# A change to a kernel

A Trainium2 kernel in raw Bass. Each change is traced through the code before it is run; then its result is given, and at the end why.

## The inputs

From the reference program:

~~~python
D_MODEL = 1024
BATCH = 1
SEQ = 256
DEPTH = 2
CHUNK = 64
EPS = 1e-6
ROPE_BASE = 10000.0
RET_HEADS = 4
RET_DIM = 128
RET_VDIM = 128
ATT_HEADS = 8
ATT_DIM = 64
ATT_LEFT_CHUNKS = 8
REL_CLIP = 128
REL_SIZE = CHUNK - 1 + REL_CLIP + 1
SB_HEADS = 16
SB_DIM = 64
SB_BLOCK = 128
N_EXPERTS = 16
N_GROUPS = 4
TOP_K = 2
D_EXPERT = 512
N_EVEN = (DEPTH + 1) // 2
N_ODD = DEPTH // 2
RET_W = RET_HEADS * RET_DIM
RET_VW = RET_HEADS * RET_VDIM
ATT_W = ATT_HEADS * ATT_DIM
EVEN_IN = 2 * RET_W + 2 * RET_VW + 3 * ATT_W
EVEN_MIX = RET_VW + ATT_W
EVEN_SPLITS = (RET_W, 2 * RET_W, 2 * RET_W + RET_VW, 2 * RET_W + 2 * RET_VW,
               2 * RET_W + 2 * RET_VW + ATT_W, 2 * RET_W + 2 * RET_VW + 2 * ATT_W)
SB_W = SB_HEADS * SB_DIM
ODD_IN = 3 * SB_W
HEAD_DIM = 64
ROPE_DIM = HEAD_DIM // 4
ROPE_THETA = 500000.0
Q_BLOCK = 128
FOX_HEADS = D_MODEL // (2 * HEAD_DIM)
NSA_HEADS = D_MODEL // (2 * HEAD_DIM)
NSA_KV_GROUPS = 2
NSA_HPG = NSA_HEADS // NSA_KV_GROUPS
def setup_inputs(seed=0):
    out = dict(first_inputs(seed))
    for name, value in second_inputs(seed + 1).items():
        if name != "x":
            out[name + "_2"] = value
    return out
def setup_inputs(seed=0):
    import zlib
    import numpy as np
    out = dict(_drawn_inputs(seed))
    spreads = {}
    factors = {'att_q_norm_g': 8.0,
     'att_k_norm_g': 3.837,
     'ev_cmp_pos_k_2': 29.431,
     'ev_cmp_pos_v_2': 4.089,
     'od_lambda_2': 8.0,
     'od_subln_g_2': 64.0,
     'att_rel_bias': 3.241}
    for name, (base, spread) in spreads.items():
        noise = np.random.default_rng([zlib.crc32(name.encode()), seed]).standard_normal(out[name].shape)
        drawn = base * np.exp(spread * noise) if base else spread * noise
        out[name] = __import__('jax').numpy.asarray(drawn.astype(out[name].dtype))
    for name, factor in factors.items():
        out[name] = (out[name] * factor).astype(out[name].dtype)
    return out
~~~

## The kernel

This version passes the check below. Parts that the changes do not touch are left out, as marked.

~~~python
import concourse.bass as bass
from concourse import mybir
from contextlib import ExitStack
import numpy as np
F32 = mybir.dt.float32
F32R = mybir.dt.float32r
I32 = mybir.dt.int32
ALU = mybir.AluOpType
ACT = mybir.ActivationFunctionType
AX = mybir.AxisListType
S, D = 256, 1024
TB = S // 128
# ... lines 13 to 15 left out
ATT_HEADS = 8
HD = 64
# ... lines 18 to 26 left out
NEG = -1.0e30
# ... lines 28 to 34 left out
MEM_ORDER = [("k", 0), ("v", 0), ("v", 1), ("k", 1)]
# ... lines 36 to 39 left out
    def __init__(self, sem, at=0):
        self.sem, self.at, self.n = sem, at, 0
    def up(self):
        self.n += 1
        return self.sem, 1
    def now(self):
        return self.sem, self.at + self.n
class Plan:
# ... lines 48 to 69 left out
    def tiles_of(self, count, **kind):
        return [self.tile(**kind) for _ in range(count)]
# ... lines 72 to 80 left out
    def turn(self, name, items):
        self.turns[name] = (self.n_turns, items)
        self.n_turns += items
# ... lines 84 to 159 left out
def build(nc, a, out):
# ... lines 161 to 163 left out
    with ctx:
# ... lines 165 to 179 left out
        QK = sb("qk_features", [128, 16, S])
# ... lines 181 to 186 left out
        CS = sb("constants", [128, a["consts"].shape[1]])
# ... lines 188 to 198 left out
        ST = sb("small", [128, 320])
# ... lines 200 to 210 left out
        SHIFT = sb("row_shifts", [128, 8])
        SUMS = sb("row_sums", [128, 8])
# ... lines 213 to 220 left out
        before = CS[:, 128:256]
        strict = CS[:, 128:512]
        upto = CS[:, 512:640]
        after = CS[:, 640:768]
        iota = CS[:, 768:896]
        causal = [CS[:, 1152:1280], CS[:, 1024:1280]]
# ... lines 227 to 235 left out
        bias = AUX[:, :].rearrange("p (h n) -> p h n", h=ATT_HEADS)
        HT = QK[:, 0:8, :]
        IN_HIGH, IN_LOW = [nc.alloc_sbuf_tensor_at(f"chunks_in_{name}", [128, SPLITS, TILE], F32, offset=places[name])
                           for name in ("weights_high", "weights_low")]
        EARLY = QK[:, 8:9, :].rearrange("p a b -> p (a b)")[:, 0:256]
# ... lines 241 to 245 left out
        PS = ctx.enter_context(nc.psum_tensor("banks", [128, 8, 512], F32))
        B = [PS[:, i, :] for i in range(8)]
# ... lines 248 to 271 left out
        vec_done, act_done = sem("vec_done"), sem("act_done")
# ... lines 273 to 275 left out
        scores_ready, shifted, probs_ready = sem("scores_ready"), sem("scores_shifted"), sem("probs_ready")
        probs_scaled, probs_turned = sem("probs_scaled"), sem("probs_transposed")
        probs_copied = [sem("probs_copied_by_act"), sem("probs_copied_by_dve")]
        values_ready, out_high, out_split = sem("weighted_values"), sem("attention_out_high"), sem("attention_out_split")
        diff_scores, diff_shifted, diff_probs = sem("diff_scores"), sem("diff_shifted"), sem("diff_probs")
        diff_joined, diff_turned, diff_copied = sem("diff_joined"), sem("diff_transposed"), sem("diff_copied")
# ... lines 282 to 293 left out
        cmp_pe, cmp_act, cmp_dve = sem("compress_pe"), sem("compress_act"), sem("compress_dve")
# ... lines 295 to 313 left out
        QF = QK[:, :, :].rearrange("p a b -> p (a b)")
# ... lines 315 to 349 left out
        AHEAD = {"a0": (4, 5), "b0": (0, 1, 12)}
# ... lines 351 to 366 left out
        CT, VC, VB, KC = TAIL[:, 0:256], TAIL[:, 256:384], TAIL[:, 384:896], TAIL[:, 896:926]
        KD4 = NB[:, :, 512:1024].rearrange("p t (x n) -> p t x n", x=4)
        XS = [NB[:, i, 0:496].rearrange("p (k n) -> p k n", k=16) for i in range(2)]
        CP = NB[:, 0, 512:768].rearrange("p (t n) -> p t n", t=TB)
        PCT = TAIL[:, 926:1182]
        possel = AUX[:, 0:2048].rearrange("p (h n) -> p h n", h=8)
        negsel = AUX[:, 2048:3072].rearrange("p (h n) -> p h n", h=8)
        GT = ST[:, 264:312].rearrange("p (t n) -> p t n", t=TB)
        DIAG = PR[:, 6144:6400].rearrange("p (t n) -> p t n", t=TB)
        JUNK = [PR[:, 2048 + 512 * i:2560 + 512 * i] for i in range(4)]
        class Pairs:
            def __init__(self, name, P=None):
                self.name, self.wide = name, name[:2] == "ca"
                self.keys = [256, 256] if self.wide else [128, 256]
                self.width = sum(self.keys)
                self.first, self.first_out, count, self.out_banks = {
# ... lines 383 to 388 stand in the diff
            def item(self, i, P):
                name = self.name
                kind, p, b = name[:2], i, 0
                if name == "b0" and i >= 4:
                    kind, p, b = "nsa", (i - 4) // 2, (i - 4) % 2
                elif name == "b0":
                    kind = "fox"
                d = dict(kind=kind, p=p, b=b, out=p, k=p, opens=True, closes=True, heads=[])
                if kind == "a0":
                    d["k"] = 4 + p
                if kind == "nsa":
                    d.update(out=4 + p, k=4 + p, opens=b == 0, closes=b == 1)
                for e in range(2):
                    h, rows = 2 * p + e, slice(HD * e, HD * (e + 1))
                    own = slice(HD * e, HD * e + 8)
                    scores = []
                    for tb in range(TB):
                        here, n = slice(tb * 128, (tb + 1) * 128), self.keys[tb]
                        if kind == "a0":
                            one = [(QK[rows, 8 + p, here], QK[rows, 12 + p, 0:n])]
                        elif kind == "ca":
                            one = [(QK[rows, p, here], MK[int(name[2])][rows, p, :])]
                        elif kind == "fox":
                            one = [(QK[rows, p, here], QK[rows, 4 + p, 0:n]), (CT[own, here], possel[own, h, 0:n]),
                                   (negsel[own, h, :], CT[own, 0:n])]
                        else:
                            one = [(QK[rows, 8 + p, here], QK[rows, 12 + 2 * b + h // 4, 0:n])]
                        scores.append(one)
                    if kind == "a0":
                        masks = [bias[:, h, 0:128], bias[:, h, 128:384]]
                        v = [P[:, jb, 3072 + HD * h:3072 + HD * (h + 1)] for jb in range(TB)]
                    elif kind == "ca":
                        masks = [nomask, nomask]
                        v = [MV[int(name[2])][:, jb, HD * h:HD * (h + 1)] for jb in range(TB)]
                    else:
                        masks = causal
                        at = 1024 + HD * h if kind == "fox" else (2440, 2696)[b] + HD * (h // 4)
                        v = [P[:, jb, at:at + HD] for jb in range(TB)]
                    d["heads"].append(dict(scores=scores, masks=masks, v=v))
                return d
            def scores_bank(self, t, e):
                return B[2 * (t % self.score_sets) + e]
            def score_cols(self, tb):
                at = sum(self.keys[:tb])
                return slice(at, at + self.keys[tb])
            def probs(self, t, e):
                at = (2 * (t % 2) + e) * self.width
                return SCRF[:, at:at + self.width]
# ... lines 437 to 445 left out
        PAIR_OUTS = {"a0": 4, "b0": 12, "ca0": 14, "ca1": 16}
        def small(ap, t):
            return ap[:, 4 * (t % 2):4 * (t % 2) + 4]
        def recips(t):
            return RC[:, 4 * (t % 4):4 * (t % 4) + 4]
        def diff_probs_at(t, i):
            at = (2 * (t % 2) + i) * 384
            return SCRF[:, at:at + 384]
# ... lines 454 to 459 left out
        def _(eng):
# ... lines 461 to 496 left out
            def mem():
                kind, l = MEM_ORDER[loaded_mems[0]]
                load(st["mem"][loaded_mems[0]], cols(a[{"k": "ca_wk_2", "v": "ca_wv_2"}[kind]][l], 0, MEM_W), KD)
# ... lines 500 to 504 left out
            def expert_source(l, kind, group, e, half):
                w = a[mats[kind]][l].rearrange("(g e) (k p) n -> g e p k n", e=PER_GROUP, p=128)
                steps = 2 if kind == "d" else 4
                return w[group, e, :, half * steps:(half + 1) * steps, :]
            def expert_slot(ap, kind):
                return ap.rearrange("p (k n) -> p k n", k=2 if kind == "d" else 4)
            def experts(l):
# ... lines 512 to 518 left out
                with eng.Fori(0, PASSES) as g:
                    for i, (kind, e) in enumerate(PASS_ORDER):
                        for half in range(2):
                            n = base + 2 * i + half
                            src = expert_source(l, kind, g, e, half)
                            for x in range(2):
                                eng.wait_ge(split_ready, 2 * (first_split + 2 * i + half - RING) + x + 1 + g * 2 * PASS_TILES)
                                load_half(n, x, src, 2 if kind == "d" else 4)
            def overflow(l):
# ... lines 528 to 531 left out
                with eng.If(over == 1):
                    eng.wait_ge(split_ready, 2 * (tiles[base + PASSES * PASS_TILES + SPLITS - 1]["split"] + 1))
                    for i, (kind, e) in enumerate(PASS_ORDER):
                        for half in range(2):
# ... lines 536 to 538 left out
                            eng.dma_start(expert_slot(slot(n), kind), expert_source(l, kind, group, e, half))\
# ... lines 540 to 615 left out
        def _(eng):
# ... lines 617 to 634 left out
            def tokens(k, tb):
                here = slice(tb * 128, (tb + 1) * 128)
# ... lines 637 to 644 left out
            def turn(name, source, busy=()):
                first, items = turns[name]
                for i in range(items):
# ... lines 648 to 655 left out
            def turns_taken(name):
                first, items = turns[name]
                for e in range(2):
                    eng.wait_ge(turn_taken[e], (first + items) // 2)
# ... lines 660 to 718 left out
            def project(name, width=lambda j: 512, between=lambda j: None, fresh=None, halfway=lambda j: None):
                for j, (ts, qs) in enumerate(st[name]):
                    group(ts, qs, width(j), None if j else fresh, lambda: halfway(j))
                    between(j)
# ... lines 723 to 758 left out
            def mem_steps(count, halves):
                for _ in range(count):
                    m, step = divmod(mem_at[0], 2 * KD)
                    (kind, l), t = MEM_ORDER[m], st["mem"][m]
                    mem_at[0] += 1
                    i, k = divmod(step, KD)
                    if step == 0:
                        loaded(t)
                    w = slot(t).rearrange("p (k n) -> p k n", k=KD)[:, k, :]
                    here = slice(i * 128, (i + 1) * 128)
                    left, right = (w[:, here], MEM_HT[l][:, k, :]) if kind == "k" else (MEM_HT[l][:, k, here], w)
                    mm = eng.matmul(halves[i], left, right, start=k == 0, stop=k == KD - 1)
                if step == 2 * KD - 1:
                    mm.then_inc(mem_used, 1)
            normed_n = [0]
            def turn_normed(name, busy=()):
                normed_n[0] += 1
                eng.wait_ge(normed, normed_n[0])
                turn(name, lambda i, tb: NB[:, tb, i * 128:(i + 1) * 128], busy)
# ... lines 778 to 794 stand in the diff
                    if t >= 2:
                        d, u = pairs.items[t - 2], u0 + t - 2
                        if t == n + 1:
                            stay_busy(0, pairs.idle[3])
                        for e in range(2):
                            eng.wait_ge(probs_copied[e], u + 1)
                        o = pairs.out_bank(d["out"])
                        if d["opens"] and d["out"] >= nb:
                            eng.wait_ge(out_split, o0 + d["out"] - nb + 1)
                        joins = d["kind"] == "nsa"
                        if joins and d["opens"]:
                            eng.matmul(o[:, 0:S], VB[:, 128 * d["p"]:128 * (d["p"] + 1)], PCT, start=True, stop=False,
                                       skip_group_check=True)
                        for jb in range(TB):
                            to = slice(128, 256) if jb and not pairs.wide else slice(0, 256)
                            for e in range(2):
                                part = pairs.turned(t - 2, e)[:, 256 * jb:256 * jb + to.stop - to.start]
                                mm = eng.matmul(o[HD * e:HD * (e + 1), to], d["heads"][e]["v"][jb], part,
                                                start=jb == 0 and not joins, stop=jb == 1 and d["closes"],
                                                skip_group_check=True)
                        mm.then_inc(values_ready, 1)
                    if 1 <= t <= n:
                        u = u0 + t - 1
                        if t <= 5:
                            stay_busy(4, pairs.idle[min(t, 2)])
                        for e in range(2):
                            eng.wait_ge(probs_scaled, 2 * u + e + 1)
                            if t >= 2:
                                eng.wait_ge(probs_copied[e], u)
                            p = pairs.probs(t - 1, e)
# ... lines 825 to 843 stand in the diff
                    if t >= 2:
                        h = t - 2
                        eng.wait_ge(diff_copied, h + 1)
                        if h >= 2:
                            eng.wait_ge(diff_out, 2 * (h - 1))
                        o, p = B[6 + h % 2], diff_turned_at(h)
                        v = [P[:, jb, 2048 + 128 * h:2048 + 128 * (h + 1)] for jb in range(TB)]
                        eng.matmul(o[:, 0:128], p[:, 0:128], v[0], start=True, stop=True)
                        eng.matmul(o[:, 128:256], p[:, 128:256], v[0], start=True, stop=False)
                        eng.matmul(o[:, 128:256], p[:, 256:384], v[1], start=False, stop=True).then_inc(diff_values, 1)
                    if 1 <= t <= ATT_HEADS:
                        h = t - 1
                        if h >= 2:
                            eng.wait_ge(diff_copied, h - 1)
                        stay_busy(4 + h % 2, 0 if h else 9)
                        eng.wait_ge(diff_joined, 2 * (h + 1))
                        for i in range(3):
                            mm = eng.transpose(B[4 + h % 2][:, i * 128:(i + 1) * 128],
                                               diff_probs_at(h, 0)[:, i * 128:(i + 1) * 128], ident)
                        mm.then_inc(diff_turned, 1)
            def gather(G):
                eng.wait_ge(slots_chosen, G + 1)
                for h in range(2):
                    at = slice(h * 512, (h + 1) * 512)
# ... lines 868 to 884 left out
            def experts_pass(m, P, G, wait_tile, exact):
                xg = [ap.rearrange("p (k n) -> p k n", k=KD) for ap in ((XG, XG) if exact else (XGH, XGL))]
                def tile_parts(kind, e, i):
                    parts = wait_tile(2 * PLACE[kind, e] + i)
                    return [ap.rearrange("p (k n) -> p k n", k=2 if kind == "d" else 4) for ap in parts]
# ... lines 890 to 1032 left out
            def retention_scores(h):
                b, kT, qT = B[(2, 3, 0, 1)[h]], QK[:, 4 + h, :], QK[:, h, :]
# ... lines 1035 to 1067 left out
            project("even_in", fresh=by_pair, between=in_even, halfway=within_even)
# ... lines 1069 to 1090 left out
            attention(Pairs("a0", P0), in_a0)
            eng.wait_ge(mod_taken, 13)
            eng.wait_ge(out_split, PAIR_OUTS["a0"])
# ... lines 1094 to 1111 left out
            project("odd_in", fresh=by_pair, between=in_odd, halfway=within_odd)
# ... lines 1113 to 1118 left out
            def stick_scores(t, stop):
# ... lines 1120 to 1122 left out
                for to, keys, asks in ((slice(0, 256), slice(0, 128), slice(0, 256)),
                                       (slice(256, 384), slice(128, 256), slice(128, 256))):
                    for e in range(2):
                        rows = slice(HD * e, HD * (e + 1))
                        mm = eng.matmul(b[:, e, to], QK[rows, 8 + t, keys], QK[rows, t, asks], start=False,
# ... lines 1128 to 1130 left out
            for t in range(STICKS + 2):
# ... lines 1132 to 1143 left out
                if t >= 2:
# ... lines 1145 to 1150 left out
                    for e in range(2):
                        h, rows = 2 * (t - 2) + e, slice(HD * e, HD * (e + 1))
                        v = [P1[:, jb, 2048 + HD * h:2048 + HD * (h + 1)] for jb in range(TB)]
                        eng.matmul(B[6][rows, 0:256], v[0], A[:, e, 0:256], start=True, stop=False)
                        mm = eng.matmul(B[6][rows, 128:256], v[1], A[:, e, 256:384], start=False, stop=True)
# ... lines 1156 to 1184 left out
            def within_ev(j):
                if j == 4:
# ... lines 1187 to 1190 left out
                    for i, at in enumerate((2056, 2184)):
                        for r in range(2):
                            for g in range(2):
                                for tb in range(TB):
                                    mm = eng.matmul(B[i][r * HD:(r + 1) * HD, g * 128 + tb * 64:g * 128 + (tb + 1) * 64],
                                                    P2[:, tb, at + g * HD:at + (g + 1) * HD],
# ... lines 1197 to 1206 left out
            for g in range(2):
                mm = eng.matmul(B[3][0:CMP_N, g * HD:(g + 1) * HD], HC[:, 30 + 15 * g:45 + 15 * g], W2V,
                                start=True, stop=True)
            mm.then_inc(cmp_pe, 1)
            def in_b0(t):
                if t == 0:
                    eng.wait_ge(cmp_act, 2)
                    eng.wait_ge(copied["act"], chunks[st["ev_in"][-1][1][-1]]["done"])
                    eng.matmul(B[6][:, 0:128], REP[0:CMP_N, :], VC[0:CMP_N, :], start=True, stop=True).then_inc(cmp_pe, 1)
                    for par in range(2):
                        for tb in range(TB):
                            for i in range(4):
                                h, at = 2 * i + par, 128 + (tb * 4 + i) * 16
                                mm = eng.matmul(B[6 + par][:, at:at + CMP_N],
                                                QK[HD * par:HD * (par + 1), 8 + i, tb * 128:(tb + 1) * 128],
                                                KC[HD * par:HD * (par + 1), (h // 4) * 15:(h // 4) * 15 + CMP_N],
                                                start=True, stop=True)
                    mm.then_inc(cmp_pe, 1)
                if t == 1:
                    eng.wait_ge(cmp_dve, 4)
            def first_b0(t):
                if t == 3:
                    eng.wait_ge(cmp_dve, 5)
                    for tb in range(TB):
                        mm = eng.transpose(B[2 + tb][:, 384:512], CP[:, tb, :], ident)
                    mm.then_inc(cmp_pe, 1)
                if t == 5:
                    eng.wait_ge(pct_copied, 1)
            eng.wait_ge(aux_loaded, 16 * 4)
            attention(Pairs("b0", P2), in_b0, first_b0)
            eng.wait_ge(out_split, PAIR_OUTS["b0"])
            project("ev_out")
            def cross(l):
                t, qs = st[f"caq{l}"]
                mem_steps(16, [B[2 + i][:, S:2 * S] for i in range(2)])
                fresh = features_of_x(busy=0)
                split(t)
                wq = pair(t, KD)
                for i, q in enumerate(qs):
                    chunk(q, [([w[:, k, i * 128:(i + 1) * 128] for w in wq], (HH[:, k, :], HL[:, k, :]))
# ... lines 1247 to 1257 left out
            def feed_forward(l):
# ... lines 1259 to 1277 left out
                def down(wait, n, s, first, last):
# ... lines 1279 to 1281 left out
                    at = lambda k, tb: slice(k * S + tb * 128, k * S + (tb + 1) * 128)
# ... lines 1283 to 1325 left out
        def _(eng):
# ... lines 1327 to 1352 left out
            def take_turned(name, dst, affine=None, split=False):
                first, items = turns[name]
                for i in range(items):
                    x = first + i
                    if x % 2 == 0:
# ... lines 1358 to 1360 left out
                        else:
                            g, s = affine(i)
                            if s is None:
                                ins = eng.activation(dst(i), B[x % 4][:, 0:S], ACT.Copy, scale=g)
                            else:
                                ins = eng.activation(dst(i), B[x % 4][:, 0:S], ACT.Identity, scale=g, bias=s)
# ... lines 1367 to 1370 left out
            def take_features(count, gain=lambda k: 1.0, first=0):
                for k in range(count):
                    features[0] += 1
                    eng.wait_ge(feature_turned, features[0])
                    eng.activation(HH[:, k, :], B[first + k % 4][:, 0:S], ACT.Copy, scale=gain(k)).then_inc(features_high, 1)
# ... lines 1376 to 1396 left out
            def take_root(src, width, count):
                eng.activation(ROOT[:, 0:width], src[:, 0:width], ACT.Sqrt, scale=1.0 / count, bias=EPS_[:, :])\
# ... lines 1399 to 1403 left out
            def norm_x(n):
                warm(ACT.Sqrt)
                for tb in range(TB):
# ... lines 1407 to 1411 left out
                    if n:
                        eng.wait_ge(squares, sq[0])
                        eng.activation(ROOT[:, tb:tb + 1], SS[:, tb:tb + 1], ACT.Sqrt, scale=1.0 / D, bias=EPS_[:, :])\
# ... lines 1415 to 1418 left out
            def root_of(sums, part, to):
# ... lines 1420 to 1422 left out
                eng.activation(ROOT[:, to:to + 1], SS[:, sums:sums + 1], ACT.Sqrt, scale=1.0 / D,
# ... lines 1424 to 1438 left out
            def norm_whole_x(done):
                warm(ACT.Sqrt)
                for tb in range(TB):
# ... lines 1442 to 1444 left out
                    eng.activation(ROOT[:, 2 + tb:3 + tb], SS[:, 4 + tb:5 + tb], ACT.Sqrt, scale=1.0 / D, bias=EPS_[:, :])\
# ... lines 1446 to 1458 left out
            def attention(pairs, ahead=(), between=lambda t: None):
                n, u0, o0 = len(pairs.items), pairs.first, pairs.first_out
                for t in range(n + 2):
                    if t < n:
                        for e in range(2):
                            for tb in range(TB):
                                i = 2 * e + tb
                                eng.wait_ge(shifted, 4 * (u0 + t) + i + 1)
                                p = pairs.probs(t, e)[:, pairs.score_cols(tb)]
                                eng.activation(p, p, ACT.Exp, scale=-1.0, bias=small(SHIFT, t)[:, i:i + 1],
                                               accum_out=small(SUMS, t)[:, i:i + 1]).then_inc(probs_ready, 1)
                    if 1 <= t <= n:
                        u = u0 + t - 1
                        eng.wait_ge(probs_turned, 2 * u + 1)
# ... lines 1473 to 1476 left out
                    if t >= 2 and pairs.items[t - 2]["closes"]:
                        d = pairs.items[t - 2]
                        eng.wait_ge(values_ready, u0 + t - 1)
# ... lines 1480 to 1482 left out
                    between(t)
            def differences():
                n = ATT_HEADS
                for t in range(n + 3):
                    if t < n:
                        for i in range(2):
                            for tb in range(TB):
                                x = 2 * i + tb
                                eng.wait_ge(diff_shifted, 4 * t + x + 1)
                                p = diff_probs_at(t, i)[:, 128 * tb:128 + 256 * tb]
                                eng.activation(p, p, ACT.Exp, scale=-1.0, bias=small(SHIFT, t)[:, x:x + 1],
                                               accum_out=small(SUMS, t)[:, x:x + 1]).then_inc(diff_probs, 1)
                    if 1 <= t <= n:
                        h = t - 1
                        eng.wait_ge(diff_turned, h + 1)
# ... lines 1498 to 1516 left out
            def take_gathered(G, l, half):
                eng.wait_ge(gathered, G * 2 + (half + 1))
                for k in range(4 * half, 4 * half + 4):
                    eng.activation(XG[:, k * 128:(k + 1) * 128], B[4 + half][:, (k % 4) * 128:(k % 4 + 1) * 128],
                                   ACT.Identity, scale=SCL[:, 2 * l + 1, k:k + 1], bias=MOD[:, l, 24 + k:25 + k])\
                       .then_inc(xg_taken, 1)
            def high_gathered(h):
                at = slice(h * 512, (h + 1) * 512)
# ... lines 1525 to 1610 left out
            def take_mem(m, halves):
                kind, l = MEM_ORDER[m]
                eng.wait_ge(mem_used, m + 1)
                eng.activation((MK if kind == "k" else MV)[l], halves, ACT.Copy)\
# ... lines 1615 to 1637 left out
            def take_a0(x, gain=1.0):
                eng.wait_ge(a0_turned, x + 1)
                eng.activation(QK[:, 2 * x:2 * x + 2, :].rearrange("p k n -> p (k n)"), B[x % 2][:, :], ACT.Copy, scale=gain)\
                    .then_inc(a0_taken, 1)
            for j, (ts, qs) in enumerate(st["even_in"]):
# ... lines 1643 to 1645 left out
                if j == 4:
                    root(32, HD)
# ... lines 1648 to 1680 left out
            attention(Pairs("a0", P0), AHEAD["a0"], in_a0)
# ... lines 1682 to 1696 left out
            take_turned("a1qk", lambda i: QK[:, i, :], lambda i: (HD ** -0.5, None) if i < 8 else None)
            eng.preload_act_table_set("natural_log_exp_and_others")
            for t in range(STICKS + 3):
                if t < STICKS:
# ... lines 1701 to 1704 left out
                    eng.activation(g, g, ACT.Exp, scale=-1.0).then_inc(*done.up())
# ... lines 1706 to 1726 left out
            for j, (ts, qs) in enumerate(st["ev_in"]):
# ... lines 1728 to 1732 left out
                if j == 5:
                    eng.wait_ge(cmp_dve, 2)
                    eng.activation(ST[:, 60:120], ST[:, 60:120], ACT.Tanh, scale=0.7978845608028654).then_inc(cmp_act, 1)
                    take_turned("b0forget", lambda i: QK[:, i, :])
# ... lines 1737 to 1740 left out
                if j == 2:
                    eng.wait_ge(copied["act"], chunks[qs[1]]["done"])
                    eng.activation(GT, P2[:, :, 2824:2848], ACT.Sigmoid).then_inc(*told.up())
                    await_ask()
                    eng.activation(SCR[:, 1, 0:16], SCR[:, 1, 0:16], ACT.Exp, scale=-1.0).then_inc(*done.up())
                    eng.wait_ge(*done.now())
                    eng.activation(SCR[:, 1, 0:16], SCR[:, 1, 0:16], ACT.Ln, bias=1.0).then_inc(*told.up())
                if j == 3:
                    take_turned("b0sparse", lambda i: QK[:, 8 + i, :])
            eng.wait_ge(cmp_pe, 2)
            eng.activation(KC, B[2][:, 0:30], ACT.Copy).then_inc(*done.up())
            eng.activation(VC[0:CMP_N, :], B[3][0:CMP_N, 0:128], ACT.Copy).then_inc(cmp_act, 1)
            def in_b0(t):
                if t == 0:
                    eng.wait_ge(cmp_dve, 4)
                    eng.activation(CP, CP, ACT.Exp).then_inc(cmp_act, 1)
            attention(Pairs("b0", P2), AHEAD["b0"], in_b0)
            norm_project("ev_out", 12)
            def cross(l):
# ... lines 1760 to 1764 left out
                take_chunks(st[f"caq{l}"][1], lambda i: QK[:, i, :])
# ... lines 1766 to 1822 left out
            def first_od(j):
                if j in (4, 5):
                    take_turned(("b1q", "b1k")[j - 4], lambda i: QK[:, 8 * (j - 4) + i, :])
# ... lines 1826 to 1839 left out
        def _(eng):
# ... lines 1841 to 1843 left out
            def settle():
                eng.wait_ge(*vec.now())
# ... lines 1846 to 1866 left out
            def take_turned(name, dst, affine=None, split=False):
                first, items = turns[name]
                for i in range(items):
# ... lines 1870 to 1883 left out
                if split:
                    for k in range(max(0, items - 2), items, 2):
                        low_features(k, 2)
            def root(width):
                roots[0] += 1
                eng.wait_ge(root_ready, roots[0])
                eng.reciprocal(RSD[:, 0:width], ROOT[:, 0:width]).then_inc(*vec.up())
# ... lines 1891 to 1897 left out
            def norm_x():
                sqn[0] += TB
                for tb in range(TB):
                    roots[0] += 1
                    eng.wait_ge(root_ready, roots[0])
                    eng.reciprocal(RSD[:, tb:tb + 1], ROOT[:, tb:tb + 1]).then_inc(*vec.up())
# ... lines 1904 to 1906 left out
            def project(name, end=len(plan.splits), between=lambda j: None, before=lambda j: None):
                for j, (ts, _) in enumerate(st[name]):
                    before(j)
                    splits(min(end, tiles[ts[1]]["split"] + 3))
                    between(j)
# ... lines 1912 to 1936 left out
            def root_taken(at):
                roots[0] += 1
                eng.wait_ge(root_ready, roots[0])
                eng.reciprocal(RSD[:, at:at + 1], ROOT[:, at:at + 1]).then_inc(*vec.up())
# ... lines 1941 to 1944 left out
            def add_normed(gain, places, done, new=True):
                seen = set()
                for i, (bank, h, tb) in enumerate(places):
# ... lines 1948 to 1951 left out
                    to = slice(h * 512, (h + 1) * 512)
                    V(NB[:, tb, to], B[bank][:, :], GB[:, gain, to], ALU.mult).then_inc(taken, 1)
                    if tb in seen:
# ... lines 1955 to 1959 left out
                        for x in range(2):
                            to = slice(x * 512, (x + 1) * 512)
# ... lines 1962 to 1975 left out
            def norm_whole_x():
                sqn[0] += TB
                for tb in range(TB):
                    diagonal(tb)
            def add_normed_project(name, gain):
                splits(tiles[st[name][1][0][1]]["split"] + 3)
                places = [(4 + q % 4, j, tb) for j, (_, qs) in enumerate(st[name]) for tb, q in enumerate(qs)]
                add_normed(gain, places, chunks[st[name][1][1][1]]["done"])
                norm_new_x()
            def rotate(v, cos, sin, half, tmp):
                x1, x2 = v[..., 0:half], v[..., half:2 * half]
                for dst, x, f in ((tmp[0], x1, cos), (tmp[1], x2, sin), (tmp[2], x1, sin), (tmp[3], x2, cos)):
                    V(dst, x, f, ALU.mult).then_inc(*vec.up())
                settle()
                V(x1, tmp[0], tmp[1], ALU.subtract).then_inc(*vec.up())
                V(x2, tmp[2], tmp[3], ALU.add).then_inc(*vec.up())
# ... lines 1992 to 2023 stand in the diff
                        if t >= 3 or (pairs.wide and t >= 2):
                            eng.wait_ge(values_ready, u if pairs.wide else u - 1)
                        eng.tensor_copy(pairs.turned(t - 1, 1), B[5][:, 0:pairs.width]).then_inc(probs_copied[1], 1)
                    if t >= 3 and pairs.items[t - 3]["closes"]:
                        d = pairs.items[t - 3]
                        eng.wait_ge(out_high, o0 + d["out"] + 1)
                        V(HL[:, d["k"], :], pairs.out_bank(d["out"])[:, 0:S], HH[:, d["k"], :].bitcast(F32), ALU.subtract)\
                            .then_inc(out_split, 1)
                    if t in ahead:
                        splits(at_split[0] + 1)
                    between(t)
# ... lines 2035 to 2040 stand in the diff
                        eng.reciprocal(r, sums).then_inc(*vec.up())
                        settle()
                        eng.scalar_tensor_tensor(out=r[:, 2:4], in0=r[:, 2:4], scalar=LAM, in1=sums[:, 0:2], op0=ALU.mult,
                                                 op1=ALU.mult).then_inc(*vec.up())
                        settle()
                        for tb in range(TB):
# ... lines 2047 to 2063 stand in the diff
                        for tb in range(TB):
                            eng.tensor_scalar(NB[:, tb, 128 * h:128 * (h + 1)], B[6 + h % 2][:, 128 * tb:128 * (tb + 1)],
                                              r[:, tb:tb + 1], None, ALU.mult).then_inc(diff_out, 1)
            def copy_ada(j, bank):
                eng.wait_ge(ada_used, 2 * (STRIPS.index(j) + 1))
                eng.tensor_copy(ACC[j % 2], B[bank][:, :]).then_inc(ada_copied, 1)
            ada_at = [0]
            def ada_steps(count):
                for _ in range(count):
                    n, k = divmod(ada_at[0], KD)
                    ada_at[0] += 1
                    j = SUMMED[n]
                    acc, t = ACC[j % 2], tiles[st["ada"][j][k // 4]]
                    w = slot(t["n"]).rearrange("p (k n) -> p k n", k=4)[:, k % 4]
                    if k % 2 == 0:
                        eng.wait_ge(w_loaded[t["slot"]][k % 4 // 2], t["loaded"])
# ... lines 2080 to 2109 left out
            def route(l):
# ... lines 2111 to 2195 left out
                eng.reciprocal(den, den).then_inc(*vec.up())
# ... lines 2197 to 2202 left out
            def low_gathered(G):
                for h in range(2):
                    at = slice(h * 512, (h + 1) * 512)
# ... lines 2206 to 2336 left out
            def in_even(j):
# ... lines 2338 to 2340 left out
                if j == 3:
                    eng.wait_ge(more_loaded, MORE)
                    eng.tensor_scalar(AG[:, 0:1], AG[:, 0:1], HD ** -0.5, None, ALU.mult).then_inc(*vec.up())
# ... lines 2344 to 2359 left out
                if j == 4:
                    root(32)
                    eng.wait_ge(copied["act"], chunks[st["even_in"][3][1][1]]["done"])
                    for tb in range(TB):
                        q = P0[:, tb, 2048:3072].rearrange("p (h n) -> p h n", h=16)
                        ins = V(q, q, wide(RSD[:, 16 * tb:16 * tb + 16].unsqueeze(2), 128, 16, HD), ALU.mult)
# ... lines 2366 to 2394 left out
            attention(Pairs("a0", P0), AHEAD["a0"], in_a0)
# ... lines 2396 to 2413 left out
            take_turned("a1qk", lambda i: QK[:, i, :], lambda i: (HD ** -0.5, None) if i < 8 else None)
# ... lines 2415 to 2467 left out
            def rope_heads(P, at, count):
                for tb in range(TB):
                    v = P[:, tb, at:at + count * HD].rearrange("p (h n) -> p h n", h=count)
# ... lines 2471 to 2477 left out
            def in_ev(j):
# ... lines 2479 to 2488 left out
                if j == 2:
# ... lines 2490 to 2493 left out
                    for tb in range(TB):
                        for i in range(4):
                            at = (2312, 2568)[i // 2] + HD * (i % 2)
                            eng.tensor_copy(KD4[:, tb, i, :].rearrange("p (r n) -> p r n", r=2),
                                            wide(P2[:, tb, at:at + HD].unsqueeze(1), 128, 2, HD)).then_inc(*vec.up())
# ... lines 2499 to 2506 left out
                if j == 3:
                    take_turned("b0sparse", lambda i: QK[:, 8 + i, :])
# ... lines 2509 to 2535 left out
            eng.wait_ge(cmp_act, 1)
# ... lines 2537 to 2539 left out
            take_turned("b0forget", lambda i: QK[:, i, :])
            eng.memset(CP, 0.0).then_inc(*vec.up())
            def in_b0(t):
                if t == 0:
                    eng.wait_ge(cmp_pe, 4)
                    for g in range(2):
                        V(VB[:, 256 * g:256 * (g + 1)].rearrange("p (n d) -> p n d", n=4),
                          wide(B[6][:, 64 * g:64 * (g + 1)].unsqueeze(1), 128, 4, HD),
                          wide(block_mask[:, 4 * g:4 * g + 4].unsqueeze(2), 128, 4, HD), ALU.mult).then_inc(*vec.up())
                    settle()
                    for par in range(2):
                        for tb in range(TB):
                            at = 128 + 64 * tb
                            eng.scalar_tensor_tensor(
                                out=CP4[:, tb, par::2, 0:CMP_N],
                                in0=B[6 + par][:, at:at + 64].rearrange("p (h c) -> p h c", c=16)[:, :, 0:CMP_N],
                                scalar=HD ** -0.5, in1=wide(cmp_add[:, tb, 0:CMP_N].unsqueeze(1), 128, 4, CMP_N),
# ... lines 2557 to 2563 left out
                if t == 1:
                    eng.wait_ge(cmp_act, 3)
# ... lines 2566 to 2572 left out
                    eng.reciprocal(sm, sm).then_inc(*vec.up())
                    settle()
                    sm3 = sm.rearrange("p (t h) -> p t h", t=TB)
                    V(sm3, sm3, GT.rearrange("p t (h b) -> p t h b", b=3)[:, :, :, 0], ALU.mult).then_inc(*vec.up())
# ... lines 2577 to 2635 left out
            for i in range(2):
                V(SCR[:, i, 0:HD], lp[:, 2 * i, :], lp[:, 2 * i + 1, :], ALU.mult).then_inc(*vec.up())
            settle()
            for i in range(2):
                eng.tensor_reduce(VAR[:, 30 + i:31 + i], SCR[:, i, 0:HD], AX.X, ALU.add)\
                   .then_inc(*((ask_act, 1) if i else vec.up()))
            P3 = pview(OD_IN)
            def in_od(j):
# ... lines 2644 to 2655 left out
                if j == 4:
                    take_turned("b1q", lambda i: QK[:, i, :])
# ... lines 2658 to 2660 left out
                if j == 5:
                    take_turned("b1k", lambda i: QK[:, 8 + i, :])
# ... lines 2663 to 2678 left out
        def _(eng):
# ... lines 2680 to 2686 left out
            for dst, src in ((EARLY, a["early"]), (SCR[:, 0:RET_HEADS, :], a["decay"])):
# ... lines 2688 to 2710 left out
def consts_of_shapes():
# ... lines 2712 to 2716 left out
    causal = np.where(p[None, :] <= p[:, None], 0.0, NEG).astype(f)
# ... lines 2718 to 2730 left out
    parts = [np.eye(128, dtype=f), lt, one, lt, le, (p[:, None] > p[None, :]).astype(f),
             np.broadcast_to(p.astype(f), (128, 128)), np.zeros((128, 256), f), causal,
# ... lines 2733 to 2735 left out
    early = np.ascontiguousarray(np.concatenate([fold(np.cos(ang)), fold(np.sin(ang))], axis=1), f)
# ... lines 2737 to 2743 left out
    for h in range(8):
        possel[h, h] = HD ** 0.5
        negsel[h, h] = -HD ** 0.5
    return consts, early, np.ascontiguousarray(decay, f), possel, negsel
# ... lines 2748 to 2754 left out
def lay_out(inputs):
# ... lines 2756 to 2758 left out
    rows = [g("norm1_g")[0], g("norm2_g")[0], g("norm1_g")[1], g("norm2_g")[1]]
    rows += [g("sandwich_g_2")[l, i] for l in range(2) for i in (0, 2, 4)] + [g("mem_norm_g_2")[l] for l in range(2)]
    z["gains_fm"] = np.ascontiguousarray(features_first(np.stack(rows)).transpose(1, 0, 2))
# ... lines 2762 to 2770 left out
    at = np.clip(np.arange(S)[:, None] - np.arange(S)[None, :], -(CHUNK - 1), 128) + CHUNK - 1
# ... lines 2772 to 2775 left out
    z["consts"], z["early"], z["decay"], z["possel"], z["negsel"] = consts_of_shapes()
    return z
def kernel(**inputs):
# ... lines 2779 to 2782 left out
    a = {n: nc.dram_tensor(f"in_{n}", v.shape, mybir.dt.from_np(v.dtype), kind="ExternalInput").ap()
         for n, v in arrays.items()}
    out = nc.dram_tensor("out_x", (1, S, D), F32, kind="ExternalOutput").ap()
    build(nc, a, out)
    r = run_bass_kernel_spmd(nc, [{f"in_{n}": v for n, v in arrays.items()}], core_ids=[0])
    return r.results[0]["out_x"]
~~~

## The check

Each version is built for the chip and then run in the instruction-level simulator with its race detector on. The run must end, and the outputs must be finite and agree with the reference within bounds. A version can fail by a data race, a semaphore race, a deadlock, NaN or inf, wrong values, a read of memory that it has not written, or a refusal by the build. The simulator fills memory that was never written with NaN and refuses most reads of bytes that still belong to an earlier tile. The race detector takes semaphore waits and drains, with what follows from them, as order. Queue order serves between TensorE's matmuls and transposes, except in the row-tile case below; on another engine it does not order a compute instruction's write after an earlier compute instruction's read, whatever the distance. It also counts as data races, when nothing orders them, two engines on one PSUM bank and 32-partition quadrant, reads included; two matmuls from different row tiles of one tiling mode into one bank and quadrant; and two Pool instructions in which different Q7 cores both read or both write the same 16 partitions, the cores being counted from each operand's start partition. A wait on an engine's compute instruction covers its earlier compute instructions. Most reads of SBUF or PSUM bytes last written under another tensor's name are refused, padding included.

## Change 1, to the kernel above

~~~diff
--- before.py
+++ after.py
@@ -383,6 +383,7 @@
                     "a0": (0, 0, 4, [2, 3]), "b0": (4, 4, 12, [6, 7]), "ca0": (16, 12, 2, [6, 7]),
                     "ca1": (18, 14, 2, [6, 7])}[name]
                 self.score_sets = 1 if name == "a0" else 2
+                self.early = 0 if name == "a0" else 1
                 self.scale = 1.0 if name == "a0" else HD ** -0.5
                 self.idle = {"a0": (0, 0, 0, 0), "b0": (0, 0, 0, 0)}.get(name, (4, 11, 0, 0))
                 self.items = [self.item(i, P) for i in range(count)]
@@ -778,17 +779,18 @@
             def attention(pairs, between=lambda t: None, first=lambda t: None):
                 n, u0, o0 = len(pairs.items), pairs.first, pairs.first_out
                 nb = len(pairs.out_banks)
-                for t in range(n + 2):
-                    if t < n:
-                        if t >= pairs.score_sets:
-                            eng.wait_ge(shifted, 4 * (u0 + t - pairs.score_sets + 1))
-                        first(t)
-                        heads = pairs.items[t]["heads"]
+                for t in range(-pairs.early, n + 2):
+                    s = t + pairs.early
+                    if s < n:
+                        if s >= pairs.score_sets:
+                            eng.wait_ge(shifted, 4 * (u0 + s - pairs.score_sets + 1))
+                        first(s)
+                        heads = pairs.items[s]["heads"]
                         for tb in range(TB):
                             last = len(heads[0]["scores"][tb]) - 1
                             for i in range(last + 1):
                                 for e in range(2):
-                                    mm = eng.matmul(pairs.scores_bank(t, e)[:, pairs.score_cols(tb)], *heads[e]["scores"][tb][i],
+                                    mm = eng.matmul(pairs.scores_bank(s, e)[:, pairs.score_cols(tb)], *heads[e]["scores"][tb][i],
                                                     start=i == 0, stop=i == last)
                                     if tb == TB - 1 and i == last:
                                         mm.then_inc(scores_ready, 1)
@@ -825,19 +827,21 @@
                             for src, dst in pairs.blocks():
                                 mm = eng.transpose(B[4 + e][:, dst:dst + 128], p[:, src:src + 128], ident)
                             mm.then_inc(probs_turned, 1)
-                    between(t)
+                    if t >= 0:
+                        between(t)
                 stay_busy(4, pairs.idle[0])
             def differences(P):
-                for t in range(ATT_HEADS + 2):
-                    if t < ATT_HEADS:
-                        if t >= 2:
-                            eng.wait_ge(diff_shifted, 4 * (t - 1))
+                for t in range(-1, ATT_HEADS + 2):
+                    s = t + 1
+                    if s < ATT_HEADS:
+                        if s >= 2:
+                            eng.wait_ge(diff_shifted, 4 * (s - 1))
                         for tb in range(TB):
                             n = 128 * (tb + 1)
                             for i in range(2):
                                 rows = slice(HD * i, HD * (i + 1))
-                                mm = eng.matmul(B[2 * (t % 2) + i][:, 128 * tb:128 * tb + n],
-                                                QK[rows, t, tb * 128:(tb + 1) * 128], QK[rows, 8 + t, 0:n],
+                                mm = eng.matmul(B[2 * (s % 2) + i][:, 128 * tb:128 * tb + n],
+                                                QK[rows, s, tb * 128:(tb + 1) * 128], QK[rows, 8 + s, 0:n],
                                                 start=True, stop=True)
                                 if tb == TB - 1:
                                     mm.then_inc(diff_scores, 1)
@@ -1992,32 +1996,38 @@
                 settle()
             def attention(pairs, ahead=(), between=lambda t: None):
                 n, u0, o0 = len(pairs.items), pairs.first, pairs.first_out
+                def shift(t):
+                    for e in range(2):
+                        eng.wait_ge(scores_ready, 2 * (u0 + t) + e + 1)
+                        if t >= 2:
+                            eng.wait_ge(probs_turned, 2 * (u0 + t - 2) + e + 1)
+                        for tb in range(TB):
+                            i, at = 2 * e + tb, pairs.score_cols(tb)
+                            eng.tensor_tensor_reduce(pairs.probs(t, e)[:, at], pairs.scores_bank(t, e)[:, at],
+                                                     pairs.items[t]["heads"][e]["masks"][tb], -pairs.scale, 3.0e38,
+                                                     ALU.add, ALU.min, small(SHIFT, t)[:, i:i + 1]).then_inc(shifted, 1)
+                def scale(t):
+                    d, u, r = pairs.items[t - 1], u0 + t - 1, recips(t - 1)
+                    eng.wait_ge(probs_ready, 4 * (u + 1))
+                    eng.reciprocal(r, small(SUMS, t - 1)).then_inc(*vec.up())
+                    settle()
+                    if d["kind"] == "nsa":
+                        at = 6 * d["p"] + 1 + d["b"]
+                        r2 = r.rearrange("p (e t) -> p t e", t=TB)
+                        V(r2, r2, GT[:, :, at:at + 4:3], ALU.mult).then_inc(*vec.up())
+                        settle()
+                    for e in range(2):
+                        for tb in range(TB):
+                            p = pairs.probs(t - 1, e)[:, pairs.score_cols(tb)]
+                            ins = eng.tensor_scalar(p, p, r[:, 2 * e + tb:2 * e + tb + 1], None, ALU.mult)
+                        ins.then_inc(probs_scaled, 1)
                 for t in range(n + 3):
+                    if pairs.early and t < n:
+                        shift(t)
                     if 1 <= t <= n:
-                        d, u, r = pairs.items[t - 1], u0 + t - 1, recips(t - 1)
-                        eng.wait_ge(probs_ready, 4 * (u + 1))
-                        eng.reciprocal(r, small(SUMS, t - 1)).then_inc(*vec.up())
-                        settle()
-                        if d["kind"] == "nsa":
-                            at = 6 * d["p"] + 1 + d["b"]
-                            r2 = r.rearrange("p (e t) -> p t e", t=TB)
-                            V(r2, r2, GT[:, :, at:at + 4:3], ALU.mult).then_inc(*vec.up())
-                            settle()
-                        for e in range(2):
-                            for tb in range(TB):
-                                p = pairs.probs(t - 1, e)[:, pairs.score_cols(tb)]
-                                ins = eng.tensor_scalar(p, p, r[:, 2 * e + tb:2 * e + tb + 1], None, ALU.mult)
-                            ins.then_inc(probs_scaled, 1)
-                    if t < n:
-                        for e in range(2):
-                            eng.wait_ge(scores_ready, 2 * (u0 + t) + e + 1)
-                            if t >= 2:
-                                eng.wait_ge(probs_turned, 2 * (u0 + t - 2) + e + 1)
-                            for tb in range(TB):
-                                i, at = 2 * e + tb, pairs.score_cols(tb)
-                                eng.tensor_tensor_reduce(pairs.probs(t, e)[:, at], pairs.scores_bank(t, e)[:, at],
-                                                         pairs.items[t]["heads"][e]["masks"][tb], -pairs.scale, 3.0e38,
-                                                         ALU.add, ALU.min, small(SHIFT, t)[:, i:i + 1]).then_inc(shifted, 1)
+                        scale(t)
+                    if not pairs.early and t < n:
+                        shift(t)
                     if 1 <= t <= n:
                         u = u0 + t - 1
                         eng.wait_ge(probs_turned, 2 * u + 2)
@@ -2035,6 +2045,17 @@
             def differences():
                 n = ATT_HEADS
                 for t in range(n + 2):
+                    if t < n:
+                        for i in range(2):
+                            eng.wait_ge(diff_scores, 2 * t + i + 1)
+                            if t >= 2:
+                                eng.wait_ge(diff_turned, t - 1)
+                            for tb in range(TB):
+                                at = slice(128 * tb, 128 + 256 * tb)
+                                eng.tensor_tensor_reduce(diff_probs_at(t, i)[:, at], B[2 * (t % 2) + i][:, at], causal[tb],
+                                                         -(HD ** -0.5), 3.0e38, ALU.add, ALU.min,
+                                                         small(SHIFT, t)[:, 2 * i + tb:2 * i + tb + 1])\
+                                   .then_inc(diff_shifted, 1)
                     if 1 <= t <= n:
                         h, r, sums = t - 1, recips(t - 1), small(SUMS, t - 1)
                         eng.wait_ge(diff_probs, 4 * (h + 1))
@@ -2047,17 +2068,6 @@
                             p1, p2 = [diff_probs_at(h, i)[:, 128 * tb:128 + 256 * tb] for i in range(2)]
                             eng.scalar_tensor_tensor(out=p1, in0=p2, scalar=r[:, 2 + tb:3 + tb], in1=p1, op0=ALU.mult,
                                                      op1=ALU.add).then_inc(diff_joined, 1)
-                    if t < n:
-                        for i in range(2):
-                            eng.wait_ge(diff_scores, 2 * t + i + 1)
-                            if t >= 2:
-                                eng.wait_ge(diff_turned, t - 1)
-                            for tb in range(TB):
-                                at = slice(128 * tb, 128 + 256 * tb)
-                                eng.tensor_tensor_reduce(diff_probs_at(t, i)[:, at], B[2 * (t % 2) + i][:, at], causal[tb],
-                                                         -(HD ** -0.5), 3.0e38, ALU.add, ALU.min,
-                                                         small(SHIFT, t)[:, 2 * i + tb:2 * i + tb + 1])\
-                                   .then_inc(diff_shifted, 1)
                     if t >= 2:
                         h, r = t - 2, recips(t - 2)
                         eng.wait_ge(diff_values, h + 1)
~~~

### Trace

1. Hunks in order.
 - Pairs: `self.early`, 0 for a0 and 1 for b0, ca0, ca1.
 - TensorE attention: the loop starts at `-early`. Scores and `first(s)` run for item s = t + early, on banks 2*(s%2)+e with semaphores `shifted` and `scores_ready`.
 - TensorE attention end: `between(t)` is guarded by t >= 0 and keeps its old t.
 - TensorE differences: scores one trip ahead, banks 2*(s%2)+i.
 - VectorE attention: `shift` and `scale` split out; shift precedes scale when early.
 - VectorE differences: the shift block moves ahead of the join block. No new buffer.

2. a0: early = 0, so the loop starts at 0, s = t, and VectorE does scale then shift. That is the old order with the same waits, so a0 is unchanged.

3. Does the pipeline of an early Pairs deadlock in its own waits? Take b0, u0 = 4.
 - TensorE t=-1: scores 0 into B0, B1, no wait. t=0: scores 1 into B2, B3, no wait, since s >= 2 is false. t=1: s=2 waits `shifted` >= 4*(4+1) = 20, which is shift(0). It then transposes item 0 after `probs_scaled` >= 9 and 10.
 - VectorE t=0: shift(0). t=1: shift(1) needs `scores_ready` 2*5+2 = 12, issued at TensorE t=0. Scale(1) needs `probs_ready` 20, from ScalarE's exp of item 0. It then waits `probs_turned` 10, from TensorE t=1.
 - Middle, VectorE t=4: shift(4) needs scores 4, issued at TensorE t=3 after shift(2). It needs `probs_turned` for item 2, issued at TensorE t=3 after scale(3). Both lie earlier.
 - Last: s = 7 is issued at t=6, and s = 8 is skipped.
 No cycle exists in these waits.

4. Are the double-buffered slots still free when shift(t) comes before scale(t)? Shift(t) writes SHIFT slot t%2, last read by the exp of item t-2. Scale(t-1) on VectorE already waited `probs_ready` for all four of item t-2. The probs slot of item t-2 is covered by `if t >= 2: eng.wait_ge(probs_turned, 2 * (u0 + t - 2) + e + 1)`. SUMS slot t%2 is written by ScalarE only after `shifted` of item t, and its reader, the reciprocal of item t-2, lies before shift(t) on VectorE; the `settle()` behind that reciprocal completes it. This closes.

5. Differences, h = 8 items. Scores s=0 and 1 need no wait, and s=2 waits `diff_shifted` >= 4, item 0. VectorE shift(t) waits `diff_turned` >= t-1, meaning item t-2, turned at TensorE t-1. Scores for t are issued at TensorE t-1 ahead of that, and the join of t-2 was done on VectorE in trip t-1. No cycle. The code just before the call, which used B2 and B3 last, is left out.

6. The hook `first_b0`. `first(3)` now runs at TensorE t=2, before item 1 is transposed. It waits `cmp_dve` 5. VectorE reaches `in_b0(1)` after `probs_turned` for item 0, issued at TensorE t=1. If the fifth increment is in `in_b0(1)`, there is no cycle; the printed part of that branch normalises CP, but the increment's line is left out. `first(5)` now runs at TensorE t=4, before item 3 is transposed. It is satisfied if `pct_copied` comes from VectorE trip 3 or earlier and not if from trip 4; that line is left out too. The CP transposes into B2 and B3 still follow the wait on `shifted` for item 1, so these banks are free of VectorE's read.

7. The hook `between`. In b0, `between(0)` opens with `eng.wait_ge(cmp_act, 2)`. Before the change TensorE did scores 0 (B0, B1), then that wait, then scores 1 (B2, B3). Now it does scores 0, scores 1, then the wait. Who still uses B2 and B3 at that moment?
 ScalarE: `eng.wait_ge(cmp_pe, 2)`, `eng.activation(KC, B[2][:, 0:30], ACT.Copy)`, and `eng.activation(VC[0:CMP_N, :], B[3][0:CMP_N, 0:128], ACT.Copy).then_inc(cmp_act, 1)`. The second copy brings `cmp_act` to 2.

8. Could another wait put scores 1 behind those reads? After the two matmuls into `B[3][0:CMP_N, ...]`, the last with `mm.then_inc(cmp_pe, 1)`, TensorE's printed lines are contiguous: two function definitions, `eng.wait_ge(aux_loaded, 16 * 4)`, then `attention(Pairs("b0", P2), in_b0, first_b0)`. `aux_loaded` counts loads by DMA and says nothing about ScalarE.
 Inside, s=0 and s=1 meet no `shifted` wait, since score_sets = 2. `first(0)` and `first(1)` do nothing, and the t >= 2 and 1 <= t blocks are skipped. Earlier waits cannot help, because ScalarE's copies start only after the `cmp_pe` increment that TensorE makes just before.

9. Footprint of scores 1. The bank is `B[2 * (t % self.score_sets) + e]`, so e=0 gives B2 and e=1 gives B3. `score_cols(0)` is 0:128 and `score_cols(1)` is 128:384, over all 128 query partitions. KC's source is B2 columns 0:30 on 128 partitions, and VC's is B3 columns 0:128 on 15 partitions. The bytes overlap directly, and so do bank and quadrant. The Trainium skill's "PSUM — Partial Sum Buffer" page says a TensorE write and a ScalarE read on one bank and quadrant must be guarded by a semaphore; nothing arbitrates them. Scores 1 can overwrite KC's source with fox scores. The order is missing on every schedule.

10. The cross attentions ca0 and ca1 also write B2 and B3 one trip sooner. `mem_steps(16, [B[2 + i][:, S:2 * S] ...])` used these banks earlier in `cross`, and `take_mem` reads them on ScalarE. The waits between are in omitted lines, so nothing is concluded there.

11. Weighing. The internal double buffering holds and no cycle shows in printed waits. The `first` hooks leave a possible deadlock that hinges on unseen lines. The certain fault is at the start of b0: TensorE's writes of item 1 into B2 and B3 are not ordered after ScalarE's KC and VC copies, because their guard `cmp_act` 2 now stands behind them. The forecast is a reported data race on those PSUM banks.

Verdict before the run: it fails with a data race (chance of passing: 5 in 100).

### Result

The version failed with a data race.

~~~text
PsumBankConflict: PSUM bank conflict (core 0): PE WRITE(banks) and the earlier Activation READ(banks) both use PSUM bank 2, partitions 0-31, and nothing orders them: the earlier instruction is Activation instruction #906 and engine PE is only synchronized with Activation instructions through #903.
Prior Instruction I-9462 : ACT Activation wait:S[compress_pe]>=2 out=[dt.float32@projected_set+6592:[[7168, 128], [1, 30]]] in=[dt.float32@banks_set+1024:[[4096, 128], [1, 30]], 0, 1, 0] func=ActivationFunctionType.Copy  update:S[act_done]++1
Current Instruction I-5240 :  PE Matmult out=[dt.float32@banks_set+1024:[[4096, 128], [1, 128]]] in=[dt.float32@qk_features_set+1280:[[4096, 64], [1, 128]], dt.float32@qk_features_set+256:[[4096, 64], [1, 128]]] start_tensor_calc=True stop_tensor_calc=False tile_size=(64, 128) tile_position=(0, 0) 
~~~

## Trying a fix

Steps 7 to 9 found this fault. PE instruction I-5240 is the first `tb` 0 score matmul of item 1, writing `B[2]` columns 0:128; Activation #906, I-9462, is the KC copy, while PE is synchronized only through #903. `first_b0` must supply `cmp_act` 2 before item 1, leaving item 0 early.

~~~diff
--- before.py
+++ after.py
@@ -1230,4 +1230,6 @@
                     eng.wait_ge(cmp_dve, 4)
             def first_b0(t):
+                if t == 1:
+                    eng.wait_ge(cmp_act, 2)
                 if t == 3:
                     eng.wait_ge(cmp_dve, 5)
~~~

The VC copy raises `cmp_act` to 2 after the KC copy, so the wait orders both reads before item 1 writes `B[2]` and `B[3]`. Both copies need only `cmp_pe` 2, which TensorE has issued, so no cycle arises and no count changes. The remaining risk is that `first_b0(5)`, now one trip sooner, deadlocks if `pct_copied` comes from VectorE trip 4; trip 3 is likely. Hooks of the cross attentions are also unseen. Chance of passing: 80 in 100.

The patched version passed the check.

The run confirms that the wait removes the race and that no deadlock follows; the patched version was not run on a chip. The patch cures the fault and keeps the early schedule, giving up only item 1's overlap with the two copies. The same wait in `in_b0(0)` is now redundant. "Both copies need only `cmp_pe` 2" is too narrow: that is the wait directly ahead of them, but ScalarE's queue must first pass its earlier work, such as the Tanh behind `eng.wait_ge(cmp_dve, 2)`. The kernel before the change already had TensorE wait for `cmp_act` 2 between the scores of items 0 and 1, so the patch asks for nothing new at that point.

## Why change 1 failed

The deciding rule is that two engines' accesses to one PSUM bank and quadrant must be ordered; it comes from the message and the PSUM skill page. Before the change, the wait in `in_b0(0)` stood between the scores of items 0 and 1 and protected both banks. By that page the chip does not arbitrate: an overlap raises `PSUM_COLLISION` and mostly corrupts the read. The harm depends on timing.

The trace in hindsight. The forecast was right, and for the real cause. Steps 7 to 9 decided it.

Step 3 is false in "s = 7 is issued at t=6, and s = 8 is skipped": the tuple `(4, 4, 12, [6, 7])` gives b0 twelve items, so s = 11 is issued at t=10 and s = 12 is skipped. Its finding of no cycle is unaffected. Step 1 gives the banks as 2*(s%2)+e for every Pairs, which is false for a0: its `score_sets` is 1, so its scores stay in B0 and B1. Nothing rests on that.

Steps 5, 6 and 10 left doubts on omitted lines: the earlier users of B2 and B3, the increments of `cmp_dve` and `pct_copied`, and the banks before ca0 and ca1. The patched version keeps all three arrangements and passes, so the check finds no fault in them.

To carry over. When a software pipeline issues matmuls one trip sooner, list every wait between the old and new positions, those in per-trip hooks included, and check which earlier access by another engine to the target PSUM banks each wait protected.
